# A change to a kernel

A Trainium2 kernel in raw Bass. Each change is traced through the code before it is run; then its result is given, and at the end why.

## The inputs

From the reference program:

~~~python
D_MODEL = 1024
BATCH = 1
SEQ = 1024
DEPTH = 2
DEC_BATCH = 8
DEC_SEQ = 1
PAST_LEN = 1024
PAGE_SIZE = 128
N_A = DEPTH // 2
N_B = DEPTH - N_A
M_HEADS = 4
M_DK = 128
M_DV = 256
M_CHUNK = 64
M_IN = 2 * M_HEADS * M_DK + 2 * M_HEADS * M_DV + 2 * M_HEADS
D_FF = 2816
CONV_W = 3
MLA_HEADS = 16
Q_LORA = 384
KV_LORA = 256
QK_NOPE = 64
QK_ROPE = 32
V_HEAD = 64
ROPE_THETA = 10000.0
Q_BLOCK = 128
ATT_SCALE = (QK_NOPE + QK_ROPE) ** -0.5
EPS = 1e-6
kernel_name = 'yoco_mlstm_mla_convffn_adaln_step'
~~~

The reference program's inputs, by name, type and shape:

~~~text
x_prompt: float32 [1, 1024, 1024]
x_sample: float32 [8, 1, 1024]
state_mlstm_C: float32 [1, 8, 4, 128, 256]
state_mlstm_n: float32 [1, 8, 4, 128]
state_mlstm_m: float32 [1, 8, 4]
state_conv: float32 [2, 8, 2, 2816]
cache_ckv: float32 [80, 128, 256]
cache_kpe: float32 [80, 128, 32]
page_table: int32 [8, 8]
c_prompt: float32 [1, 1024]
c_sample: float32 [8, 1024]
g_norm1: float32 [2, 1024]
g_norm2: float32 [2, 1024]
w_ada: float32 [2, 1024, 6144]
b_ada: float32 [2, 6144]
w_up: float32 [2, 1024, 5632]
w_conv: float32 [2, 3, 2816]
b_conv: float32 [2, 2816]
w_down: float32 [2, 2816, 1024]
w_m_in: float32 [1, 1024, 3080]
b_m_gates: float32 [1, 8]
g_m_head: float32 [1, 4, 256]
w_m_out: float32 [1, 1024, 1024]
g_kv_in: float32 [1024]
w_ada_kv: float32 [1024, 2048]
b_ada_kv: float32 [2048]
w_dkv: float32 [1024, 288]
g_kv: float32 [256]
w_uk: float32 [256, 16, 64]
w_uv: float32 [256, 16, 64]
w_dq: float32 [1, 1024, 384]
g_q: float32 [1, 384]
w_uq: float32 [1, 384, 1536]
w_o: float32 [1, 1024, 1024]
g_final: float32 [1024]
~~~

## The kernel

This version passes the check below. Parts that the changes do not touch are left out, as marked.

~~~python
from contextlib import ExitStack, contextmanager
import concourse.bass as bass
from concourse import mybir
F32 = mybir.dt.float32
F32R = mybir.dt.float32r
I32 = mybir.dt.int32
ALU = mybir.AluOpType
ACT = mybir.ActivationFunctionType
AX = mybir.AxisListType
P = 128
D = 1024
KT = D // P
SEQ = 1024
NS = 8
NT = SEQ + NS
# ... lines 16 to 18 left out
DV = 256
NCK = SEQ // P
NF = 2816 // P
EPS = 1e-6
MH = 16
KVL = 256
ATT_SCALE = float(64 + 32) ** -0.5
# ... lines 26 to 29 left out
G_HEAD, GPH = 4, 3
G_FF = G_HEAD + GPH * HEADS
U_GATES = 0
U_HEAD, UPH = 1, 8
# ... lines 34 to 42 left out
T_HEAD, TPH = 3, 22
# ... lines 44 to 100 left out
class Steps:
    def __init__(self, eng, sem):
        self.eng, self.sem, self.base, self.k, self.i, self.per = eng, sem, 0, 0, None, 0
    def done(self, ins):
        ins.then_inc(self.sem, 1)
        self.k += 1
    def sync(self):
        at = self.base + self.k
        self.eng.wait_ge(self.sem, at if self.i is None else self.i * self.per + at)
    def link(self, ins):
        self.done(ins)
        self.sync()
    @contextmanager
    def loop(self, start, end, per):
        self.base += self.k - start * per
        self.k, self.per = 0, per
        with self.eng.Fori(start, end) as i:
            self.i = i
            yield i
            assert self.k == per, (self.k, per)
        self.base += end * per
# ... lines 122 to 125 left out
def program(nc, t, ctx):
# ... lines 127 to 133 left out
    def flat(T, n, off=0):
        o = 1536 * (T % 2) + off
        return psf[:, o:o + n]
# ... lines 137 to 162 left out
    ident = R("ident", [P, P])
    ones = R("ones", [P, P])
# ... lines 165 to 172 left out
    nbuf_m = R("norm_buf_m", [P, 4160])
# ... lines 174 to 179 left out
    hs = R("h_tokens", [P, NCK, DV + 1])
    o_va = R.at
    va = R("v_aug", [P, NCK, DV + 1])
    o_bc = R.at
    bc = R("row_bcast", [P, 2, NT])
    cs = R("state_s", [P, NS, DV])
    caug = R("state_p", [P, DV + 1])
    ns_ = R("n_s", [P, NS])
    bs = R("emn_s", [P, NS])
# ... lines 189 to 191 left out
    kiw, prod = R("kiw", [P, NS]), R("prod", [P, NS])
    vs = R("v_rows", [NS, DV])
    sd, sh, sq2 = R("s_den", [P, 2, NS]), R("s_h", [P, 2, NS]), R("s_sq", [P, 2, NS])
    sv, hv, hd = R("s_var", [P, 2, NS]), R("h_var", [P, 3, NCK]), R("h_den", [P, 2, NCK])
# ... lines 196 to 199 left out
    rstd_m = Region(o_bc)("rstd_m", [P, NT])
    Q = Region(o_pair)
    g_, li, lf, m_ = (Q(n, [HEADS, NT]) for n in ("gate_g", "gate_li", "gate_lf", "gate_m"))
    Q = Region(o_hs)
    t3 = Q("gate_cols", [96, SEQ])
    rows = Q("gate_rows", [HEADS, 3, NT])
    Q = Region(o_bc + 4128)
    b_ = Q("gate_b", [HEADS, NT])
    Q = Region(o_bc + 8256)
    reset = Q("gate_reset", [HEADS, SEQ])
# ... lines 210 to 217 stand in the diff
             m=m_, b=b_, t3=t3, rows=rows, reset=reset, tmp=tmp,
             act_per=22, dve_per=PER["dve_m"])
    B0 = dict(hnh=hnh_m, hnl=hnl_m, acc=acc_m, rstd=rstd_m,
              sq=nbuf_m[:, 0:2048].rearrange("p (j n) -> p j n", j=2),
              xr=nbuf_m[:, 0:2048].rearrange("p (j n) -> p j n", j=2),
              hf=nbuf_m[:, 2048:4096].rearrange("p (j n) -> p j n", j=2))
    R = Region(LIMIT - 2 * 4 * KT * P)
    hi.append(R("w_hi2", [P, KT, P], F32R))
    lo.append(R("w_lo2", [P, KT, P], F32R))
    R = Region(o_va)
# ... lines 228 to 232 left out
    araw0 = Region(BASE)("ada_raw_start", [P, 4 * G_HEAD, KT, P])
    def ffn_buffers(n):
        R = Region(BASE)
        d = {}
        d["hnh"], d["hnl"] = R(f"hn_head_f{n}", [P, KT, NT], F32R), R(f"hn_rest_f{n}", [P, KT, NT], F32R)
# ... lines 238 to 275 left out
    BL = dict(hnh=hn_L[0], hnl=hn_L[1], acc=acc_l, rstd=rstd_l,
# ... lines 277 to 345 left out
    dve_step = sem("dve_step")
    full = sem("full")
# ... lines 348 to 364 left out
    samp_pe = sem("samp_pe")
    samp_dve = sem("samp_dve")
# ... lines 367 to 370 left out
    hs_ready = sem("hs_ready")
    hho_ready = sem("hho_ready")
    qw_ready = sem("qw_ready")
    dm_ready = sem("dm_ready")
    decay_ready = sem("decay_ready")
    cs_scaled = sem("cs_scaled")
    samp_var = sem("samp_var")
    samp_dev = sem("samp_dev")
# ... lines 379 to 422 left out
    a0_loaded = [sem(f"a0_loaded{g}") for g in range(G_HEAD)]
    free = [sem("free0"), sem("free1")]
    kv_loaded = [sem(f"kv_loaded{j}") for j in range(4)]
    A = Steps(nc.scalar, act_step)
    def fl(eng, T, i=0, tper=0):
        eng.wait_ge(full, T + 1 + i * tper)
    def ev(eng, T, i=0, tper=0):
        eng.wait_ge(free[T % 2], T // 2 + 1 + i * (tper // 2))
    def take(T, i=0, tper=0):
        if not (isinstance(i, int) and T // 2 + i * (tper // 2) == 0):
            nc.tensor.wait_ge(free[T % 2], T // 2 + i * (tper // 2))
    def load_unit(u, i=0, per=0, n=KT):
        if not (isinstance(i, int) and u + i * per < 2):
            nc.sync.wait_ge(w_split, u - 1 + i * per)
        at = u + i * per
        nc.sync.dma_start(raw[u % 2][:, 0:n, :], t["w_units"][bass.ds(at, 1), :, 0:n, :]
                          .rearrange("a p k c -> p (a k) c")).then_inc(w_loaded[u % 2], 16)
    def split_unit(u, i, per, free_fill, tper, n=KT):
        pool, s = nc.gpsimd, ring(u + per)
        pool.wait_ge(w_loaded[u % 2], (u // 2 + 1) * 16 + i * (per // 2 * 16))
        if free_fill is not None:
            fl(pool, free_fill, i, tper)
        pool.tensor_tensor(hi[s][:, 0:n, :], raw[u % 2][:, 0:n, :],
                           ones[:, :].unsqueeze(1).to_broadcast([P, n, P]), ALU.mult).then_inc(w_head, 1)
        pool.wait_ge(w_head, u + 1 + i * per)
        pool.tensor_tensor(lo[s][:, 0:n, :], raw[u % 2][:, 0:n, :], hi[s][:, 0:n, :].bitcast(F32),
                           ALU.subtract).then_inc(w_split, 1)
    def ring(u):
        if u < U_FF0:
            return [0, 1, 0, 1, 0, 0, 1, 0, 3][0 if u == U_GATES else 1 + (u - U_HEAD) % UPH]
        return (u - U_FF0) % 3
    def load_ada(u, i=0, per=0):
        if not (isinstance(i, int) and u + i * per < 4 * G_HEAD + 2):
            nc.sync.wait_ge(a_used, u - 1 + i * per)
        at = u + i * per
        nc.sync.dma_start(araw[u % 2][:, :, :], t["ada_units"][bass.ds(at, 1)]
                          .rearrange("a p k c -> p (a k) c")).then_inc(a_loaded[u % 2], 16)
    def pe_ada_units(g, parts, bank, i=0, per=0, before=None):
        pe = nc.tensor
        if 0 in parts and before is not None:
            pe.wait_ge(a_free, before + i * per)
        for a in parts:
            pe.wait_ge(a_loaded[a % 2], (2 * (g - G_HEAD) + a // 2 + 1) * 16 + i * (per * 32))
            pe_ada_unit(a, bank, araw[a % 2][:, :, :]).then_inc(a_used, 1)
    def pe_ada_unit(a, bank, w):
        for k in range(2):
            kt = 2 * a + k
            q = 32 * (kt % 4)
            mm = nc.tensor.matmul(ps[q:q + 32, bank, :], sc[:, kt * NC9:kt * NC9 + 32],
                                  w[:, 4 * k:4 * k + 4, :].rearrange("p q c -> p (q c)"),
                                  start=(kt < 4), stop=(kt >= 4))
# ... lines 474 to 481 left out
    def dve_ada_rows(g, bank, i=0, per=0):
        nc.vector.wait_ge(a_used, 4 * g + 4 + i * (per * 4))
        nc.vector.tensor_copy(ada_rows[g >= G_FF - 1][:, bank - 6, :], ps[:, bank, :]).then_inc(a_rows, 1)
    def pe_ada_turn(g, bank, i=0, per=0):
        pe = nc.tensor
        pe.wait_ge(a_rows, g + 1 + i * per)
# ... lines 488 to 491 left out
    def dve_ada(g, bank, i=0, per=0):
        dve = nc.vector
        dve.wait_ge(a_turned, g + 1 + i * per)
        at = 4 * g + i * (4 * per)
        dve.tensor_tensor(mod[:, bass.ds(at, 4), :],
                          ps[:, bank, 0:4 * NC9].rearrange("p (n c) -> p n c", c=NC9),
                          b_ada[:, bass.ds(at, 4)].unsqueeze(2).to_broadcast([P, 4, NC9]),
                          ALU.add).then_inc(a_free, 1)
    def products(out, wh, wl, xh, xl, cols, first, last):
        for p_, (w, v) in enumerate(((wh, xh), (wh, xl), (wl, xh))):
            for c, (a, b) in enumerate(cols):
                mm = nc.tensor.matmul(out(c), w, v[:, a:b], start=(first and p_ == 0),
# ... lines 504 to 510 stand in the diff
        for kt in range(KT):
            if wait_k is not None:
                pe.wait_ge(hn_ready, wait_k + kt)
            mm = products(lambda c: slot(T)[:, c, :], hi[s][:, kt, :], lo[s][:, kt, :],
# ... lines 515 to 520 stand in the diff
        pe.wait_ge(w_split, u + 2)
        for g in range(2):
            take(T + g)
        for kt in range(KT):
            pe.wait_ge(hn_ready, wait_k + max(kt, samples))
            for g in range(2):
                mm = products(lambda c: slot(T + g)[:, c, :], hi[s[g]][:, kt, :], lo[s[g]][:, kt, :],
                              xh[:, kt, :], xl[:, kt, :], THIRDS, kt == 0, kt == KT - 1)
                if kt == KT - 1:
                    mm.then_inc(full, 1)
    def pe_down(us, i, per, T, tper, tiles, tile_ready=None):
        nc.tensor.wait_ge(w_split, us[-1] + 1 + i * per)
        for m in range(KT):
            take(T + m, i, tper)
            for j, (u, (xh, xl)) in enumerate(zip(us, tiles)):
                if m == 0 and tile_ready is not None:
                    tile_ready(j)
                mm = products(lambda c: slot(T + m)[:, c, :], hi[ring(u + per)][:, m, :],
                              lo[ring(u + per)][:, m, :], xh, xl, THIRDS, j == 0, j == len(us) - 1)
            mm.then_inc(full, 1)
    def dve_add_down(T, i, tper, gate, tmp):
        dve = nc.vector
        for m in range(KT):
            fl(dve, T + m, i, tper)
# ... lines 545 to 552 left out
            dve.tensor_tensor(tmp[:, m, :], v[:, 2, SEQ - 2 * CH:CH], mod[:, gate + m, 1:NC9],
                              ALU.mult).then_inc(free[(T + m) % 2], 1)
        ev(dve, T + KT - 1, i, tper)
        dve.tensor_tensor(x[:, :, SEQ:NT], x[:, :, SEQ:NT], tmp[:, :, :], ALU.add)\
           .then_inc(x_done, 1)
    def act_squares(n, x_final, B):
        act = nc.scalar
        for k in range(KT):
            x_final(k)
            used = 6 * n + (0 if k < 2 else max(1, k - 2))
            if used:
                act.wait_ge(sq_used, used)
# ... lines 565 to 584 left out
    def pe_total(n, r, T, B):
        pe = nc.tensor
        pe.wait_ge(sq_used, 6 * n + 6)
        take(T)
        for a, b in SUMS[:2]:
            pe.matmul(flat(T, b - a, a), ones[:, :], B["acc"][:, a:b], start=True, stop=False)
        pe.wait_ge(sq_ready, 9 * n + 8)
        for a, b in SUMS[:2]:
            pe.matmul(flat(T, b - a, a), ones[:, :], B["sq"][:, 1, a:b], start=False, stop=True)
        pe.wait_ge(ss_ready, r + 1)
        pe.matmul(flat(T, NS, SEQ), ones[:, :], B["acc"][:, SEQ:NT], start=True, stop=True)\
          .then_inc(full, 1)
    def act_rstd(T, width, dst):
        act = nc.scalar
        A.link(act.activation(ln_now[:, :], ones[:, 0:1], ACT.Ln))
        fl(act, T)
        A.link(act.activation(dst, flat(T, NT), ACT.Ln, scale=1.0 / width, bias=eps[:, 0:1]))
        act.activation(dst, dst, ACT.Exp, scale=-0.5).then_inc(free[T % 2], 1)
    def dve_norm_out(n, T, gain, scale_tile, shift_tile, B, S, used=None, keep=False, between=None):
        dve = nc.vector
        hnh, hnl, xr, hf, rstd = B["hnh"], B["hnl"], B["xr"], B["hf"], B["rstd"]
        S.done(dve.scalar_tensor_tensor(amul[:, :, :], mod[:, scale_tile:scale_tile + KT, :], 1.0,
                                        gn[:, gain, :].unsqueeze(2).to_broadcast([P, KT, NC9]),
                                        ALU.add, ALU.mult))
        if not keep:
            ev(dve, T)
        for k in range(KT + 1):
# ... lines 612 to 616 left out
            if k == (1 if used is None else 4):
                S.link(dve.tensor_tensor(nsm[:, :, :], x[:, :, SEQ:NT],
                                         rstd[:, SEQ:NT].unsqueeze(1).to_broadcast([P, KT, NS]), ALU.mult))
# ... lines 620 to 622 left out
                if used is not None:
                    fl(dve, used)
                    between()
                S.link(dve.tensor_copy(hnh[:, :, SEQ:NT], nsm[:, :, :]))
                dve.tensor_tensor(hnl[:, :, SEQ:NT], nsm[:, :, :], hnh[:, :, SEQ:NT].bitcast(F32),
                                  ALU.subtract).then_inc(hn_ready, 1)
            if k:
                dve.wait_ge(hf_ready, 8 * n + k)
                dve.tensor_tensor(hnl[:, k - 1, 0:SEQ], hf[:, (k - 1) % 2, :],
                                  hnh[:, k - 1, 0:SEQ].bitcast(F32), ALU.subtract)\
                   .then_inc(hn_ready, 1)
    def act_norm_out(n, shift_tile, B, used=None):
        act = nc.scalar
        for k in range(KT):
            if used is not None and k < KT - 1:
                act.wait_ge(hn_used, k + 1)
            elif used is not None:
                fl(act, used)
            act.wait_ge(xr_ready, 8 * n + k + 1)
            if k >= 2:
                act.wait_ge(hn_ready, 9 * n + k - (used is not None and k <= 4))
# ... lines 644 to 647 left out
            act.activation(B["hnh"][:, k, 0:SEQ], B["hf"][:, k % 2, :], ACT.Copy).then_inc(hf_ready, 1)
# ... lines 649 to 651 left out
    def sp_ffn(U, ada, l, F):
        def adas(u, i=0):
            if ada is not None:
# ... lines 655 to 658 left out
        if ada is not None:
            adas(4 * ada)
        fl(nc.sync, (T_N1, T_N3)[l])
# ... lines 662 to 665 left out
        if ada is not None:
            adas(4 * (ada + 1))
        with nc.sync.Fori(1, 11) as i:
            for k in range(6):
                load_unit(U + 4 - 6 + k, i, 6)
                if ada is not None and k in (2, 5):
# ... lines 672 to 684 left out
    def pe_ffn(n, U, T, F, ada):
        pe = nc.tensor
        hnh, hnl, hh, hl = F["hnh"], F["hnl"], F["hh"], F["hl"]
# ... lines 688 to 694 left out
        if ada is not None:
            pe_ada_units(ada + 1, range(2, 4), 7)
        if ada is not None:
# ... lines 698 to 700 left out
        def down(i, per, tper, U2, T2):
            pe.wait_ge(h_ready, base + 2 * i)
            pe_down([U2, U2 + 1], i, per, T2, tper, [(hh[:, f, :], hl[:, f, :]) for f in range(2)])
        with pe.Fori(1, 11) as i:
            for g in range(2):
                pe_up(U + 4 + g - 6, i, 6, T + 4 + g - 12, 12, hnh, hnl)
            if ada is not None:
                pe_ada_units(ada + 2 - 1, range(2), 6, i, 1, ada + 2 - 1)
            down(i, 6, 12, U + 6 - 6, T + 6 - 12)
            if ada is not None:
                pe_ada_units(ada + 2 - 1, range(2, 4), 6, i, 1)
            for g in range(2):
                pe_up(U + 8 + g - 6, i, 6, T + 14 + g - 12, 12, hnh, hnl)
                if ada is not None and g == 0:
                    pe_ada_turn(ada + 2 - 1, 6, i, 1)
        down(11, 0, 0, U + 64, T + 4 + 120)
    def conv_tile(S_dve, F, f, i, T, tper, hbase):
# ... lines 718 to 721 left out
        ev(dve, T, i, tper)
# ... lines 723 to 736 left out
        fl(dve, T + 1, i, tper)
        dve.wait_ge(sil_ready, hbase + 2 * i + f + 1)
        dve.tensor_tensor(ht[:, f, :].rearrange("p (c n) -> p c n", n=CH),
                          si[:, :].rearrange("p (c n) -> p c n", n=CH), slot(T + 1),
                          ALU.mult).then_inc(free[(T + 1) % 2], 1)
# ... lines 742 to 745 left out
    def dve_ffn(S, n, layer, T, F, gate, ada):
# ... lines 747 to 750 left out
        def round_(i, tper, T2, first):
            S.done(dve.tensor_copy(F["cwl"][:, :, :], F["cw"][:, bass.ds(2 * i, 2), :]))
            S.link(dve.tensor_copy(F["cbl"][:, :, :, :], F["cb"][:, bass.ds(2 * i, 2), :, :]))
            conv_tile(S, F, 0, i, T2, tper, hbase)
            if ada is not None and first:
                dve_ada_rows(ada, 6)
            if not first:
                dve_add_down(T2 + 2, i, tper, gate, F["tmp"])
                if ada is not None:
                    dve_ada_rows(ada + 2 - 1, 6, i, 1)
            rest_of_h(F, 0, i, hbase)
            conv_tile(S, F, 1, i, T2 + (2 if first else 10), tper, hbase)
            if ada is not None and first:
# ... lines 764 to 766 left out
            elif ada is not None:
# ... lines 768 to 771 left out
        per = 2 + 14 + 1
        with S.loop(1, 11, per) as i:
# ... lines 774 to 776 left out
        dve.sem_inc(co_ready, 1)
    def act_ffn(n, layer, T, F):
        act = nc.scalar
        hbase = 22 * layer
        def tile(f, i, T2, tper, first):
            if not first:
                act.wait_ge(cv_ready, hbase + 2 * i + f - 1)
            elif layer:
# ... lines 785 to 787 left out
            fl(act, T2, i, tper)
            act.activation(F["aext"][:, f, 2:].rearrange("p (c n) -> p c n", n=CH), slot(T2), ACT.Copy)\
               .then_inc(free[T2 % 2], 1)
            act.wait_ge(cv_ready, hbase + 2 * i + f + 1)
            act.activation(F["sil"][:, :], F["cv"][:, :], ACT.Silu).then_inc(sil_ready, 1)
            ev(act, T2 + 1, i, tper)
            if not first:
                fl(act, T + 13 - 12, i, 12)
# ... lines 796 to 801 left out
    def head_fill(h):
        if isinstance(h, int) and h == 0:
            return lambda k: T_HEAD + k - (k < 3)
        return lambda k: T_HEAD + k
    def sp_mlstm(M):
        sp = nc.sync
        rows, bc, bs = M["rows"], M["bc"], M["bs"]
        for k in range(4):
            load_unit(U_HEAD + k)
            if k:
                for a in range(2):
                    load_ada(4 * G_HEAD + 2 * (k - 1) + a)
# ... lines 814 to 819 left out
        def head_loads(h):
            rs = t["row_scratch"][bass.ds(h, 1)]
            sp.dma_start(bc[:, :, :], rs[:, 0:2, :].to_broadcast([P, 2, NT])).then_inc(head_loaded, 16)
            sp.dma_start(bs[:, :], rs[:, 2, SEQ:NT].to_broadcast([P, NS])).then_inc(head_loaded, 16)
            sp.dma_start(M["cs"][:, :, :], t["state_C"][bass.ds(h, 1)].rearrange("h b d v -> d (h b) v"))\
# ... lines 825 to 827 left out
        def head_outs(h):
            sp.dma_start(t["C_prompt"][bass.ds(h, 1)].rearrange("h d v -> d (h v)"), M["caug"][:, 0:DV])\
              .then_inc(head_out, 16)
            sp.dma_start(t["n_prompt"][bass.ds(h, 1)].rearrange("h d v -> d (h v)"), M["caug"][:, DV:DV + 1])\
              .then_inc(head_out, 16)
            sp.dma_start(t["C_sample"][bass.ds(h, 1)].rearrange("h b d v -> d (h b) v"), M["cs"][:, :, :])\
# ... lines 834 to 836 left out
        def units(h, ks):
            for k in ks:
                load_unit(U_HEAD + k, h, UPH)
        def ada(h, ks):
            for k in ks:
                load_ada(4 * G_HEAD + k, h, 4 * GPH)
# ... lines 843 to 849 left out
        with sp.Fori(1, HEADS) as h:
            units(h, range(2))
            ada(h, range(2))
            sp.wait_ge(head_free, h)
            head_outs(h - 1)
            sp.wait_ge(head_out, 64 * h)
            head_loads(h)
            rest_of_head(h, range(2, 7))
            units(h, [7])
        sp.wait_ge(head_free, HEADS)
# ... lines 860 to 866 stand in the diff
                at = used0 if isinstance(h, int) and h + shift == 0 else used
                split_unit(U_HEAD + shift * UPH + k, h, UPH, at[k] + shift * TPH, TPH)
        split_unit(0, 0, 0, None, 0)
        split_unit(U_HEAD, 0, 0, None, 0)
        split_unit(U_HEAD + 1, 0, 0, T_GATES, 0)
        units(0, range(2, UPH))
        units(0, range(2), 1)
        with nc.gpsimd.Fori(1, HEADS - 1) as h:
            units(h, range(2, UPH))
            units(h, range(2), 1)
        units(HEADS - 1, range(2, UPH))
    def gate_rows(S, M):
# ... lines 879 to 881 left out
        fl(dve, T_GATES)
# ... lines 883 to 885 left out
        dve.tensor_copy(c3(g[:, :]), v[64:64 + HEADS]).then_inc(free[T_GATES % 2], 1)
        ev(dve, T_GATES)
# ... lines 888 to 891 left out
        dve.sem_inc(row_dve, 1)
# ... lines 893 to 904 left out
        S.done(dve.tensor_tensor(ck(rows[:, 1, 0:SEQ]), ck(rows[:, 0, 0:SEQ]),
                                 M["mp"][:, :].unsqueeze(2).to_broadcast([HEADS, NCK, P]), ALU.add))
        S.done(dve.tensor_tensor(rows[:, 0, SEQ:NT], li[:, SEQ:NT], m[:, SEQ:NT], ALU.subtract))
        S.done(dve.tensor_tensor(ck(g[:, 0:SEQ]), ck(t3[0:HEADS, :]),
                                 ck(rows[:, 0, 0:SEQ])[:, :, P - 1:P].to_broadcast([HEADS, NCK, P]),
                                 ALU.add))
        S.sync()
        dve.sem_inc(row_dve, 1)
        fl(dve, T_COLS)
        dve.tensor_copy(M["cols"][:, :, :, :].rearrange("p h q c -> p c q h"),
                        flat(T_COLS, SEQ).rearrange("p (c q z) -> p c q z", c=NCK, z=32)[:, :, 0:3, 0:HEADS])\
           .then_inc(free[T_COLS % 2], 1)
    def act_rows(M, second):
# ... lines 918 to 931 left out
        act.sem_inc(rows_ready, 1)
    def pe_mlstm(M):
        pe = nc.tensor
        hnh, hnl = M["hnh"], M["hnl"]
        pe_up_two(U_GATES, T_GATES, hnh, hnl, 2)
        qT, kT, vT, va, p_, wk, qw, ca, hs = (M[n] for n in ("qT", "kT", "vT", "va", "p", "wk", "qw", "caug", "hs"))
        ck = lambda a, c: a[:, c * P:(c + 1) * P]
        def cols():
            pe.wait_ge(rows_ready, 1)
            take(T_COLS)
            for c in range(NCK):
                mm = pe.transpose(flat(T_COLS, 96, c * P), M["t3"][:, c * P:(c + 1) * P], ident[0:96, 0:96])
            mm.then_inc(full, 1)
        def head(h):
            T = head_fill(h)
            for k in range(4):
                if k or not isinstance(h, int):
                    pe_up(U_HEAD + k, h, UPH, T(k), TPH, hnh, hnl)
                if isinstance(h, int) and k == 2:
                    cols()
                if k == 3:
                    pe_ada_turn(G_HEAD, 6, h, GPH)
                pe_ada_units(G_HEAD + k // 2, range(2 * (k % 2), 2 * (k % 2) + 2), 6 + k // 2, h, GPH,
                             G_HEAD if k == 0 else None)
            for k, src in ((4, kT[:, :]), (5, vT[:, 0, :]), (6, vT[:, 1, :])):
                ev(pe, T(k - 3), h, TPH)
                take(T(k), h, TPH)
                for c in range(NCK):
                    mm = pe.transpose(flat(T(k), P, c * P), ck(src, c), ident[:, :])
                mm.then_inc(full, 1)
            ev(pe, T(0), h, TPH)
            take(T(7), h, TPH)
# ... lines 964 to 999 stand in the diff
                pe.matmul(H, ck(p_, c), va[:, c, :], start=True, stop=False)
                pe.wait_ge(c_upd, 1 + c + 8 * h)
                pe.matmul(flat(T(9), DV + 1, 1024), wk[:, c, :], va[:, c, :], start=True, stop=True)\
# ... lines 1003 to 1016 stand in the diff
                    lambda j: pe.wait_ge(hho_ready, 1 + j + 2 * h))
            pe_ada_turn(G_HEAD + 2, 6, h, GPH)
        head(0)
        with pe.Fori(1, HEADS) as h:
            head(h)
    def act_mlstm(M):
        act = nc.scalar
        act_rows(M, False)
        def head(h):
            T = head_fill(h)
            c3 = lambda a: a.rearrange("p (c n) -> p c n", n=CH)
            def evac(k, dst, func=ACT.Copy, **kw):
                fl(act, T(k), h, TPH)
                act.activation(c3(dst), slot(T(k)), func, **kw).then_inc(free[T(k) % 2], 1)
            evac(0, M["qT"][:, :], scale=float(P) ** -0.5)
            if isinstance(h, int):
                act_rows(M, True)
            evac(1, M["kT"][:, :])
            evac(2, M["vT"][:, 0, :])
            evac(3, M["vT"][:, 1, :])
            act.wait_ge(dm_ready, 1 + h)
            act.activation(M["dm"][:, :, :], M["dm"][:, :, :], ACT.Exp).then_inc(decay_ready, 1)
            fl(act, T(4), h, TPH)
            for c in range(NCK):
                ins = act.activation(M["wk"][:, c, :], flat(T(4), P, c * P), ACT.Copy,
                                     scale=M["colh"][:, 1, c:c + 1])
                if c < NCK - 1:
                    A.done(ins)
                else:
                    ins.then_inc(free[T(4) % 2], 1)
            act.wait_ge(head_loaded, 64 + 64 * h)
            for b in range(NS):
                ins = act.activation(M["cs"][:, b, :], M["cs"][:, b, :], ACT.Copy,
                                     scale=M["bc"][:, 1, SEQ + b:SEQ + b + 1])
                if b < NS - 1:
# ... lines 1052 to 1060 stand in the diff
                    fl(act, T(9), h, TPH)
                A.link(act.activation(M["hs"][:, c, 0:DV], flat(T(9), DV, 512 * (c % 2)), ACT.Square,
                                      accum_out=M["hv"][:, 0, c:c + 1]))
                act.activation(M["hs"][:, c, :], flat(T(9), DV + 1, 512 * (c % 2)), ACT.Copy)\
                   .then_inc(h_free, 1)
            act.activation(M["hv"][:, 1, :], M["hv"][:, 0, :], ACT.Sqrt, scale=1.0 / DV)\
               .then_inc(hsq_ready, 1)
# ... lines 1068 to 1075 stand in the diff
        with A.loop(1, HEADS, M["act_per"]) as h:
            head(h)
    def dve_mlstm(S, M):
        dve = nc.vector
        gate_rows(S, M)
        ev(dve, T_COLS)
        def head(h):
            T = head_fill(h)
            bc, colh, caug, cs, ns = M["bc"], M["colh"], M["caug"], M["cs"], M["ns"]
            dve.wait_ge(head_loaded, 64 + 64 * h)
            S.link(dve.tensor_copy(colh[:, :, :], M["cols"][:, bass.ds(h, 1), :, :]))
            S.done(dve.memset(M["va"][:, :, DV:DV + 1], 1.0))
            dve.memset(caug[:, :], 0.0).then_inc(c_upd, 1)
            for c in range(NCK):
                ins = dve.scalar_tensor_tensor(M["dm"][:, c, :], bc[:, 0, c * P:(c + 1) * P],
                                               colh[:, 0, c:c + 1], M["cmask"][:, :], ALU.add, ALU.min)
                if c < NCK - 1:
                    S.done(ins)
                else:
                    ins.then_inc(dm_ready, 1)
            ev(dve, T(0), h, TPH)
            dve.tensor_tensor(M["qw"][:, :], M["qT"][:, 0:SEQ], bc[:, 1, 0:SEQ], ALU.mult)\
               .then_inc(qw_ready, 1)
            ev(dve, T(1), h, TPH)
            q_s, k_s = M["qT"][:, SEQ:NT], M["kT"][:, SEQ:NT]
            S.done(dve.tensor_tensor(M["kiw"][:, :], k_s, bc[:, 0, SEQ:NT], ALU.mult))
            S.link(dve.tensor_tensor(ns[:, :], ns[:, :], bc[:, 1, SEQ:NT], ALU.mult))
            S.link(dve.tensor_tensor(ns[:, :], ns[:, :], M["kiw"][:, :], ALU.add))
            S.done(dve.tensor_tensor(M["prod"][:, :], ns[:, :], q_s, ALU.mult))
            dve_ada_rows(G_HEAD, 6, h, GPH)
            dve_ada(G_HEAD, 6, h, GPH)
            dve_ada_rows(G_HEAD + 1, 7, h, GPH)
            for j in range(2):
                fl(dve, T(5 + j), h, TPH)
                dve.tensor_copy(M["va"][:, :, j * P:(j + 1) * P],
                                flat(T(5 + j), SEQ).rearrange("p (c n) -> p c n", n=P))\
                   .then_inc(free[T(5 + j) % 2], 1)
            fl(dve, T(7), h, TPH)
# ... lines 1114 to 1150 stand in the diff
                if c < NCK - 1:
                    dve.wait_ge(h_full, c + 1 + 7 * h)
                else:
                    fl(dve, T(9), h, TPH)
                    dve.wait_ge(h_free, NCK + 8 * h)
                w = bc[:, 1, (c + 1) * P - 1:(c + 1) * P]
# ... lines 1157 to 1162 stand in the diff
            S.link(dve.reciprocal(hd[:, 1, :], hd[:, 0, :]))
            dve.wait_ge(hsq_ready, 1 + h)
            S.link(dve.tensor_tensor(hv[:, 1, :], hv[:, 1, :], hd[:, 1, :], ALU.mult))
            dve.tensor_tensor(hv[:, 1, :], hv[:, 1, :], hv[:, 1, :], ALU.mult).then_inc(hvar_ready, 1)
            dve.wait_ge(hdev_ready, 1 + h)
            S.link(dve.reciprocal(hd[:, 0, :], hv[:, 2, :]))
            S.link(dve.tensor_tensor(hd[:, 0, :], hd[:, 0, :], hd[:, 1, :], ALU.mult))
# ... lines 1170 to 1180 stand in the diff
                dve.scalar_tensor_tensor(of[:, j, 0:SEQ], flat(T2, SEQ), M["ghl"][:, j:j + 1],
                                         M["so"][:, j, 0:SEQ], ALU.mult, ALU.mult)\
                   .then_inc(free[T2 % 2], 1)
                ev(dve, T2, h, TPH)
                S.sync()
                dve.sem_inc(of_ready, 1)
                dve.wait_ge(oh_ready, j + 1 + 2 * h)
                dve.tensor_tensor(M["ol"][:, j, :], M["of"][:, j, :], M["oh"][:, j, :].bitcast(F32),
                                  ALU.subtract).then_inc(hho_ready, 1)
            dve_ada_rows(G_HEAD + 2, 6, h, GPH)
            dve.sem_inc(head_free, 1)
            dve.wait_ge(a_free, G_HEAD + 2 + h * GPH)
            dve_add_down(T(14), h, TPH, GT1, M["tmp"])
            dve_ada(G_HEAD + 2, 6, h, GPH)
# ... lines 1195 to 1202 left out
    HALF = [slice(0, 64), slice(64, P)]
# ... lines 1204 to 1206 left out
    def ring_take(step):
        F = AT[step]
# ... lines 1209 to 1224 left out
    def pool_split(name, after):
# ... lines 1226 to 1229 left out
        if after is not None:
            filled(pool, after)
        pool.tensor_tensor(h_, r_, ones[:, :].unsqueeze(1).to_broadcast([P, n, P]), ALU.mult).then_inc(w_head, 1)
# ... lines 1233 to 1236 left out
    def pool_attention(L, N):
        pool = nc.gpsimd
        fl(pool, T_DQ + 2)
# ... lines 1240 to 1244 left out
        def one(tile, r):
            n = r.stop - r.start
            v = ones[r, :].unsqueeze(1).to_broadcast([n, NCK, P])
# ... lines 1248 to 1303 left out
    def ident_row(r):
        return ones[r, :].unsqueeze(1).to_broadcast([r.stop - r.start, NCK, P])
# ... lines 1306 to 1313 left out
    def sp_mla():
# ... lines 1315 to 1317 left out
        for pos, name in enumerate(SPLIT_UNITS):
# ... lines 1319 to 1321 left out
            elif name[0] == "values":
# ... lines 1323 to 1328 left out
    def pe_latent(B, L):
        pe_up_two(U_DKV, T_DKV, B["hnh"], B["hnl"], 9 * 2 + 2)
        pe_up(U_DKV + 2, 0, 0, T_DKV + 2, 0, B["hnh"], B["hnl"], part_used=hn_used)
        pe_up_two(U_DQ, T_DQ, B["hnh"], B["hnl"], 9 * 3 + 2, 2)
        pe_up(U_DQ + 2, 0, 0, T_DQ + 2, 0, B["hnh"], B["hnl"])
        pe = nc.tensor
        for r, T, sums in ((3, T_CKN, L["ck_sum"]), (4, T_QN, L["cq_sum"])):
            pe.wait_ge(ss_ready, r + 1)
            take(T)
            for a, b in SUMS:
                mm = pe.matmul(flat(T, b - a, a), ones[:, :], sums[:, a:b], start=True, stop=True)
            mm.then_inc(full, 1)
    def latent_squares(S, T, raw_, tiles, sums, two):
# ... lines 1342 to 1350 left out
        dve.sem_inc(ss_ready, 1)
    def latent_split(S, T, raw_, tiles, gcol, rstd, xh, xl, first):
# ... lines 1353 to 1361 left out
        dve.sem_inc(lat_split, 1)
    def act_latent_raw(T, raw_, tiles):
        act = nc.scalar
        for k in range(tiles):
            fl(act, T + k)
            act.activation(raw_[:, k, :].rearrange("p (c n) -> p c n", n=CH), slot(T + k), ACT.Copy)\
               .then_inc(free[(T + k) % 2], 1)
    def act_latent_head(T, raw_, tiles, rstd, xh, first):
        act = nc.scalar
        act_rstd(T, tiles * P, rstd)
        for k in range(tiles):
            act.wait_ge(lat_ready, first + k + 1)
            act.activation(xh[:, k, :], raw_[:, k, :], ACT.Copy).then_inc(lat_head, 1)
    def dve_latent(S, B, L):
        dve = nc.vector
        T = T_DKV + 2
        cos, sin, ta, tb = L["cos"], L["sin"], L["ta0"], L["tb0"]
        c3 = lambda a: a.rearrange("p (c n) -> p c n", n=CH)
        def rope_products():
            S.done(dve.tensor_tensor(c3(ta[64:96, :]), slot(T)[64:96], c3(cos[64:96, :]), ALU.mult))
            dve.tensor_tensor(c3(tb[64:96, :]), slot(T)[96:128], c3(sin[96:128, :]), ALU.mult)\
               .then_inc(free[T % 2], 1)
# ... lines 1384 to 1394 left out
        dve.sem_inc(latent_out, 1)
        latent_split(S, T_QN, L["cqr"], 3, lambda k: gn[:, 5, 2 + k:3 + k], L["cq_sum"],
                     L["cqh"], L["cql"], 2)
    def pe_attention(L, N):
# ... lines 1399 to 1413 left out
        def projection(step, part, p):
            split_done(pe, ("heads", p))
            xh, xl = (ckh, ckl) if part == 2 else (cqh, cql)
# ... lines 1417 to 1465 left out
        def turn(h):
# ... lines 1467 to 1469 left out
            pe.transpose(ring_slot(step, P)[0:NCK], N["nm"][:, h % 2, :], ident[:, :]).then_inc(ring_full, 1)
# ... lines 1471 to 1545 left out
    def act_attention(L, N):
# ... lines 1547 to 1553 left out
        act.activation(N["id_r"][:, :], ident[:, :], ACT.Copy).then_inc(att_const, 1)
# ... lines 1555 to 1597 left out
    def dve_attention(S, L, N):
# ... lines 1599 to 1603 left out
        dve.sem_inc(k_rot_rest, 1)
        S.link(dve.tensor_copy(kl[1][ROT[1], :], kl[0][ROT[0], :].bitcast(F32)))
        dve.sem_inc(k_rot_rest, 1)
        def row_inverse(h):
# ... lines 1608 to 1611 left out
            dve.reciprocal(N["rinv"][:, :], ring_slot(step, 512)).then_inc(ring_free[AT[step] % 3], 1)
        def normalize(h):
# ... lines 1614 to 1618 left out
            for half in range(2):
                ins = dve.tensor_tensor(at[HALF[e], :, half, :],
                                        ps[HALF[half], 6 + e, :].rearrange("p (n q) -> p n q", q=P),
                                        N["rinv"][HALF[half], :].rearrange("p (n q) -> p n q", q=P), ALU.mult)
                if half:
                    ins.then_inc(o_free, 1)
# ... lines 1625 to 1642 left out
        def rests(p):
            for e in range(2):
                dve.wait_ge(q_head, 2 * p + e + 1)
                ins = dve.scalar_tensor_tensor(ql[e][HALF[e], :], ring_slot(("queries", p))[HALF[e]], ATT_SCALE,
                                               qh[e][HALF[e], :].bitcast(F32), ALU.mult, ALU.subtract)
                if e:
                    ins.then_inc(ring_free[AT["queries", p] % 3], 1)
                else:
                    S.done(ins)
            for e in range(2):
                dve.wait_ge(k_head, 2 * p + e + 1)
                ins = dve.tensor_tensor(kl[e][HALF[e], :], ring_slot(("keys", p))[HALF[e]],
                                        kh[e][HALF[e], :].bitcast(F32), ALU.subtract)
                if e:
                    ins.then_inc(ring_free[AT["keys", p] % 3], 1)
                else:
                    S.done(ins)
        def rope_samples(p):
# ... lines 1661 to 1668 left out
            dve.sem_inc(smp_dve, 1)
        def evict(step):
            F = AT.get(step)
# ... lines 1672 to 1741 left out
    def pe_two_sequences(hp, i, Z):
        pe = nc.tensor
        for j in range(2):
# ... lines 1745 to 1747 left out
            for a in range(2):
# ... lines 1749 to 1753 left out
                mm.then_inc(full, 1)
            for g in range(NCK):
                mm = pe.transpose(flat(T(2), P, g * P)[0:32], kp[:, g, :], ident[:, :])
            mm.then_inc(full, 1)
        for j in range(2):
# ... lines 1759 to 1769 left out
            mm.then_inc(full, 1)
# ... lines 1771 to 1794 left out
    def pe_samples(Z, L, N):
# ... lines 1796 to 1817 left out
        for m in range(KT):
            u = NMOD + m
            pe.wait_ge(a_loaded[u % 2], (u // 2 + 1 - 2 * G_HEAD) * 16)
# ... lines 1821 to 1824 left out
    def act_samples(Z):
        act = nc.scalar
        c = lambda T, a, i, dst, src: (fl(act, T, i, TS),
                                       act.activation(dst, src, ACT.Copy).then_inc(free[T % 2], 1))
        with act.Fori(0, NS // 4) as i:
            for hp in range(2):
# ... lines 1831 to 1835 left out
                for j in range(2):
                    T = T_SAMP + 8 * hp + 6 + j
                    act.wait_ge(z_nm, 1 + j + 2 * hp + 4 * i)
                    act.activation(Z["pr"][j][:, :], flat(T, SEQ + 1)[0:MH], ACT.Exp, bias=Z["nm"][:, j:j + 1],
                                   accum_out=Z["rs"][:, j:j + 1]).then_inc(free[T % 2], 1)
    def dve_samples(S, Z, L, N):
# ... lines 1842 to 1844 left out
        dve.sem_inc(z_dve, 1)
        dve.wait_ge(z_pe, 2)
        S.link(dve.tensor_copy(Z["ql"][:, :, :, :], ps[:, 6, 0:KVL].rearrange("p (a h b) -> p a b h", a=2, h=MH)))
        with S.loop(0, NS // 4, Z["dve_per"]) as i:
            for hp in range(2):
                for j in range(2):
# ... lines 1851 to 1856 left out
                    dve.sem_inc(z_qb, 1)
# ... lines 1858 to 1862 left out
                for j in range(2):
# ... lines 1864 to 1868 left out
                    dve.sem_inc(z_ptc, 1)
# ... lines 1870 to 1886 left out
        dve.sem_inc(z_dve, 1)
# ... lines 1888 to 1996 left out
    def _(dve):
        S = Steps(dve, dve_step)
        dve.memset(eps[:, :], EPS).then_inc(ones_ready, 1)
        dve.memset(ones[:, :], 1.0).then_inc(ones_ready, 1)
# ... lines 2001 to 2010 left out
        dve.wait_ge(a_free, G_HEAD)
# ... lines 2012 to 2037 left out
def kernel(**a):
# ... lines 2039 to 2076 left out
    for i in range(4):
        for pp in range(2):
            hs = slice(4 * i + 2 * pp, 4 * i + 2 * pp + 2)
# ... lines 2080 to 2149 left out
~~~

## The check

Each version is built for the chip and then run in the instruction-level simulator with its race detector on. The run must end, and the outputs must be finite and agree with the reference within bounds. A version can fail by a data race, a semaphore race, a deadlock, NaN or inf, wrong values, a read of memory that it has not written, or a refusal by the build. The simulator fills memory that was never written with NaN and refuses most reads of bytes that still belong to an earlier tile.

## Change 1, to the kernel above

~~~diff
--- before.py
+++ after.py
@@ -210,8 +210,8 @@
     nb = lambda t_, k, n=SEQ: t_[:, k * n:(k + 1) * n]
     M = dict(hnh=hnh_m, hnl=hnl_m, qT=nbuf_m[:, 0:NT], kT=nbuf_m[:, NT:2 * NT],
              vT=nbuf_m[:, 2 * NT:4 * NT].rearrange("p (j n) -> p j n", j=2),
-             so=nbuf_m[:, 0:2 * NT].rearrange("p (j n) -> p j n", j=2),
-             of=nbuf_m[:, 2 * NT:4 * NT].rearrange("p (j n) -> p j n", j=2),
+             of=nbuf_m[:, 0:2 * NT].rearrange("p (j n) -> p j n", j=2),
+             so=nbuf_m[:, 2 * NT:4 * NT].rearrange("p (j n) -> p j n", j=2),
              dm=dm, p=p_, wk=wk, qw=qw, oh=oh, ol=ol, hs=hs, va=va, bc=bc, cs=cs, caug=caug, ns=ns_,
              bs=bs, cols=cols, colh=colh, cmask=cmask, kiw=kiw, prod=prod, vs=vs, sd=sd, sh=sh,
              sq2=sq2, sv=sv, hv=hv, hd=hd, gh=gh, ghl=ghl, bg=bg, m0=m0, mp=mp, g=g_, li=li, lf=lf,
@@ -504,7 +504,7 @@
                                       stop=(last and p_ == 2))
         return mm
     THIRDS = [(c * CH, (c + 1) * CH) for c in range(3)]
-    def pe_up(u, i, per, T, tper, xh, xl, wait_k=None, part_used=None):
+    def pe_up(u, i, per, T, tper, xh, xl, wait_k=None, part_used=None, between=None):
         pe, s = nc.tensor, ring(u + per)
         pe.wait_ge(w_split, u + 1 + i * per)
         take(T, i, tper)
@@ -515,6 +515,8 @@
                           xh[:, kt, :], xl[:, kt, :], THIRDS, kt == 0, kt == KT - 1)
             if part_used is not None and kt < KT - 1:
                 mm.then_inc(part_used, 1)
+            if between is not None and kt < KT - 1:
+                between(kt)
         mm.then_inc(full, 1)
     def pe_up_two(u, T, xh, xl, wait_k, samples=0):
         pe, s = nc.tensor, (ring(u), ring(u + 1))
@@ -860,7 +862,7 @@
         head_outs(HEADS - 1)
         sp.wait_ge(head_out, 64 * HEADS)
     def pool_mlstm():
-        used = [T_HEAD + f for f in (12 - TPH, -1, 0, 1, 3, 2, 10, 9)]
+        used = [T_HEAD + f for f in (10 - TPH, -1, 0, 1, 3, 2, 8, 9)]
         used0 = [None, T_GATES, head_fill(0)(0), head_fill(0)(1), head_fill(0)(3), head_fill(0)(2)] + used[6:]
         def units(h, ks, shift=0):
             for k in ks:
@@ -964,36 +966,13 @@
             for c in range(NCK):
                 mm = pe.matmul(flat(T(7), P, c * P), ck(kT, c), ck(qT, c), start=True, stop=True)
             mm.then_inc(full, 1)
-            take(T(8), h, TPH)
-            for j in range(2):
-                mm = pe.transpose(flat(T(8), P, 1024 + j * P)[0:NS], vT[:, j, SEQ:NT], ident[:, :])
-            mm.then_inc(samp_pe, 1)
             pe_ada_turn(G_HEAD + 1, 7, h, GPH)
-            for g in range(2):
-                pe.wait_ge(samp_dve, 1 + g + 5 * h)
-                for b in range(4):
-                    bb = 4 * g + b
-                    mm = pe.matmul(flat(T(8), DV, b * DV), ident[0:NS, bb:bb + 1].to_broadcast([NS, P]),
-                                   M["vs"][:, :], start=True, stop=True)
-                mm.then_inc(samp_pe, 1)
-            pe.wait_ge(samp_dve, 4 + 5 * h)
-            pe.matmul(flat(T(8), NS, 1024), ones[:, :], M["prod"][:, :], start=True, stop=True)
-            for j in range(2):
-                for b in range(NS):
-                    o = 1024 + NS + j * NS + b
-                    mm = pe.matmul(flat(T(8), 1, o), M["cs"][:, b, j * P:(j + 1) * P],
-                                   qT[:, SEQ + b:SEQ + b + 1], start=True, stop=True)
-            mm.then_inc(samp_pe, 1)
-            pe.wait_ge(samp_dve, 5 + 5 * h)
-            for j in range(2):
-                mm = pe.matmul(flat(T(8), NS, 1024 + 64), ones[:, :], M["sq2"][:, j, :],
-                               start=(j == 0), stop=(j == 1))
-            mm.then_inc(full, 1)
-            for k in (4, 5, 6, 7):
-                ev(pe, T(k), h, TPH)
-            pe.wait_ge(qw_ready, 1 + h)
-            take(T(9), h, TPH)
-            for c in range(NCK):
+            def chunk(c):
+                if c == 0:
+                    for k in (4, 5, 6, 7):
+                        ev(pe, T(k), h, TPH)
+                    pe.wait_ge(qw_ready, 1 + h)
+                    take(T(9), h, TPH)
                 if c >= 2:
                     pe.wait_ge(h_free, c - 1 + 8 * h)
                 H = flat(T(9), DV + 1, 512 * (c % 2))
@@ -1003,14 +982,53 @@
                   .then_inc(c_full, 1)
                 mm = pe.matmul(H, ck(qw, c), ca[:, :], start=False, stop=True)
                 mm.then_inc(full if c == NCK - 1 else h_full, 1)
+            def sample_values():
+                take(T(11), h, TPH)
+                for j in range(2):
+                    mm = pe.transpose(flat(T(11), P, 1024 + j * P)[0:NS], vT[:, j, SEQ:NT], ident[:, :])
+                mm.then_inc(samp_pe, 1)
+            def sample_rows(g):
+                pe.wait_ge(samp_dve, 1 + g + 5 * h)
+                for b in range(4):
+                    bb = 4 * g + b
+                    mm = pe.matmul(flat(T(11), DV, b * DV), ident[0:NS, bb:bb + 1].to_broadcast([NS, P]),
+                                   M["vs"][:, :], start=True, stop=True)
+                mm.then_inc(samp_pe, 1)
+            def sample_products():
+                pe.wait_ge(samp_dve, 4 + 5 * h)
+                pe.matmul(flat(T(11), NS, 1024), ones[:, :], M["prod"][:, :], start=True, stop=True)
+                for j in range(2):
+                    for b in range(NS):
+                        o = 1024 + NS + j * NS + b
+                        mm = pe.matmul(flat(T(11), 1, o), M["cs"][:, b, j * P:(j + 1) * P],
+                                       qT[:, SEQ + b:SEQ + b + 1], start=True, stop=True)
+                mm.then_inc(samp_pe, 1)
+            def beside_o0(kt):
+                if kt:
+                    chunk(kt - 1)
+            def beside_o1(kt):
+                if kt == 0:
+                    sample_values()
+                elif kt in (1, 3):
+                    sample_rows(kt // 2)
+                elif kt == 5:
+                    sample_products()
+            pe_up(U_HEAD + 4, h, UPH, T(8), TPH, hnh, hnl, between=beside_o0)
+            pe_ada_units(G_HEAD + 2, range(2), 6, h, GPH, G_HEAD + 1)
+            chunk(NCK - 2)
+            chunk(NCK - 1)
+            pe_up(U_HEAD + 5, h, UPH, T(10), TPH, hnh, hnl, between=beside_o1)
+            pe_ada_units(G_HEAD + 2, range(2, 4), 6, h, GPH)
+            pe.wait_ge(samp_dve, 5 + 5 * h)
             for j in range(2):
-                pe_up(U_HEAD + 4 + j, h, UPH, T(10 + 2 * j), TPH, hnh, hnl)
-                pe_ada_units(G_HEAD + 2, range(2 * j, 2 * j + 2), 6, h, GPH, G_HEAD + 1 if j == 0 else None)
-                take(T(11 + 2 * j), h, TPH)
-                if j == 0:
-                    pe.wait_ge(hs_ready, 1 + h)
+                mm = pe.matmul(flat(T(11), NS, 1024 + 64), ones[:, :], M["sq2"][:, j, :],
+                               start=(j == 0), stop=(j == 1))
+            mm.then_inc(full, 1)
+            pe.wait_ge(hs_ready, 1 + h)
+            for j in range(2):
+                take(T(12 + j), h, TPH)
                 for c in range(NCK):
-                    mm = pe.transpose(flat(T(11 + 2 * j), P, c * P), hs[:, c, j * P:(j + 1) * P], ident[:, :])
+                    mm = pe.transpose(flat(T(12 + j), P, c * P), hs[:, c, j * P:(j + 1) * P], ident[:, :])
                 mm.then_inc(full, 1)
             pe_down([U_HEAD + 6, U_HEAD + 7], h, UPH, T(14), TPH,
                     [(M["oh"][:, j, :], M["ol"][:, j, :]) for j in range(2)],
@@ -1052,9 +1070,9 @@
                     A.done(ins)
                 else:
                     ins.then_inc(cs_scaled, 1)
-            act.wait_ge(samp_var, 1 + h)
-            act.activation(M["sv"][:, 1, :], M["sv"][:, 0, :], ACT.Sqrt).then_inc(samp_dev, 1)
             for c in range(NCK):
+                if c == NCK - 2:
+                    evac(8, M["so"][:, 0, :], ACT.Sigmoid)
                 if c < NCK - 1:
                     act.wait_ge(h_full, c + 1 + 7 * h)
                 else:
@@ -1068,8 +1086,10 @@
             act.wait_ge(hvar_ready, 1 + h)
             act.activation(M["hv"][:, 2, :], M["hv"][:, 1, :], ACT.Sqrt, bias=eps[:, 0:1])\
                .then_inc(hdev_ready, 1)
+            evac(10, M["so"][:, 1, :], ACT.Sigmoid)
+            act.wait_ge(samp_var, 1 + h)
+            act.activation(M["sv"][:, 1, :], M["sv"][:, 0, :], ACT.Sqrt).then_inc(samp_dev, 1)
             for j in range(2):
-                evac(10 + 2 * j, M["so"][:, j, :], ACT.Sigmoid)
                 act.wait_ge(of_ready, j + 1 + 2 * h)
                 act.activation(M["oh"][:, j, :], M["of"][:, j, :], ACT.Copy).then_inc(oh_ready, 1)
         head(0)
@@ -1114,37 +1134,7 @@
             dve.wait_ge(decay_ready, 1 + h)
             dve.tensor_tensor(M["p"][:, :], flat(T(7), SEQ), M["dm"][:, :, :].rearrange("p c n -> p (c n)"),
                               ALU.mult).then_inc(free[T(7) % 2], 1)
-            dve.wait_ge(samp_pe, 1 + 4 * h)
-            dve.tensor_copy(M["vs"][:, :], flat(T(8), DV, 1024)[0:NS]).then_inc(samp_dve, 1)
             dve_ada(G_HEAD + 1, 7, h, GPH)
-            dve.wait_ge(cs_scaled, 1 + h)
-            for g in range(2):
-                dve.wait_ge(samp_pe, 2 + g + 4 * h)
-                for b in range(4):
-                    bb = 4 * g + b
-                    ins = dve.scalar_tensor_tensor(cs[:, bb, :], flat(T(8), DV, b * DV),
-                                                   M["kiw"][:, bb:bb + 1], cs[:, bb, :], ALU.mult, ALU.add)
-                    if b < 3:
-                        S.done(ins)
-                    else:
-                        ins.then_inc(samp_dve, 1)
-            S.sync()
-            dve.sem_inc(samp_dve, 1)
-            dve.wait_ge(samp_pe, 4 + 4 * h)
-            sd, sh = M["sd"], M["sh"]
-            S.link(dve.tensor_copy(sd[:, 1, :], flat(T(8), NS, 1024)))
-            S.link(dve.scalar_tensor_tensor(sd[:, 0, :], sd[:, 1, :], -1.0, sd[:, 1, :], ALU.mult, ALU.max))
-            S.link(dve.tensor_tensor(sd[:, 0, :], sd[:, 0, :], M["bs"][:, :], ALU.max))
-            S.link(dve.reciprocal(sd[:, 1, :], sd[:, 0, :]))
-            S.link(dve.tensor_tensor(sh[:, :, :], flat(T(8), 2 * NS, 1024 + NS)
-                                     .rearrange("p (j b) -> p j b", b=NS),
-                                     sd[:, 1:2, :].to_broadcast([P, 2, NS]), ALU.mult))
-            dve.tensor_tensor(M["sq2"][:, :, :], sh[:, :, :], sh[:, :, :], ALU.mult).then_inc(samp_dve, 1)
-            fl(dve, T(8), h, TPH)
-            dve.tensor_scalar(M["sv"][:, 0, :], flat(T(8), NS, 1024 + 64), 1.0 / DV, EPS, ALU.mult, ALU.add)\
-               .then_inc(samp_var, 1)
-            dve.wait_ge(samp_dev, 1 + h)
-            dve.reciprocal(sd[:, 1, :], M["sv"][:, 1, :]).then_inc(free[T(8) % 2], 1)
             for c in range(NCK):
                 dve.wait_ge(c_full, c + 1 + 8 * h)
                 dve.wait_ge(c_upd, c + 1 + 8 * h)
@@ -1157,6 +1147,21 @@
                 dve.scalar_tensor_tensor(caug[:, :], caug[:, :], w, flat(T(9), DV + 1, 1024),
                                          ALU.mult, ALU.add)\
                    .then_inc(c_upd if c < NCK - 1 else free[T(9) % 2], 1)
+            dve.wait_ge(samp_pe, 1 + 4 * h)
+            dve.tensor_copy(M["vs"][:, :], flat(T(11), DV, 1024)[0:NS]).then_inc(samp_dve, 1)
+            dve.wait_ge(cs_scaled, 1 + h)
+            for g in range(2):
+                dve.wait_ge(samp_pe, 2 + g + 4 * h)
+                for b in range(4):
+                    bb = 4 * g + b
+                    ins = dve.scalar_tensor_tensor(cs[:, bb, :], flat(T(11), DV, b * DV),
+                                                   M["kiw"][:, bb:bb + 1], cs[:, bb, :], ALU.mult, ALU.add)
+                    if b < 3:
+                        S.done(ins)
+                    else:
+                        ins.then_inc(samp_dve, 1)
+            S.sync()
+            dve.sem_inc(samp_dve, 1)
             hs, hd, hv = M["hs"], M["hd"], M["hv"]
             S.link(dve.scalar_tensor_tensor(hd[:, 0, :], hs[:, :, DV], -1.0, hs[:, :, DV], ALU.mult, ALU.max))
             S.link(dve.tensor_tensor(hd[:, 0, :], hd[:, 0, :], colh[:, 2, :], ALU.max))
@@ -1170,11 +1175,26 @@
             dve.tensor_tensor(hs[:, :, 0:DV], hs[:, :, 0:DV],
                               hd[:, 0, :].unsqueeze(2).to_broadcast([P, NCK, DV]), ALU.mult)\
                .then_inc(hs_ready, 1)
+            dve.wait_ge(samp_pe, 4 + 4 * h)
+            sd, sh = M["sd"], M["sh"]
+            S.link(dve.tensor_copy(sd[:, 1, :], flat(T(11), NS, 1024)))
+            S.link(dve.scalar_tensor_tensor(sd[:, 0, :], sd[:, 1, :], -1.0, sd[:, 1, :], ALU.mult, ALU.max))
+            S.link(dve.tensor_tensor(sd[:, 0, :], sd[:, 0, :], M["bs"][:, :], ALU.max))
+            S.link(dve.reciprocal(sd[:, 1, :], sd[:, 0, :]))
+            S.link(dve.tensor_tensor(sh[:, :, :], flat(T(11), 2 * NS, 1024 + NS)
+                                     .rearrange("p (j b) -> p j b", b=NS),
+                                     sd[:, 1:2, :].to_broadcast([P, 2, NS]), ALU.mult))
+            dve.tensor_tensor(M["sq2"][:, :, :], sh[:, :, :], sh[:, :, :], ALU.mult).then_inc(samp_dve, 1)
+            fl(dve, T(11), h, TPH)
+            dve.tensor_scalar(M["sv"][:, 0, :], flat(T(11), NS, 1024 + 64), 1.0 / DV, EPS, ALU.mult, ALU.add)\
+               .then_inc(samp_var, 1)
+            dve.wait_ge(samp_dev, 1 + h)
+            dve.reciprocal(sd[:, 1, :], M["sv"][:, 1, :]).then_inc(free[T(11) % 2], 1)
             S.link(dve.tensor_tensor(sh[:, :, :], sh[:, :, :], sd[:, 1:2, :].to_broadcast([P, 2, NS]), ALU.mult))
             S.link(dve.tensor_copy(M["ghl"][:, :], M["gh"][:, bass.ds(h, 1), :]))
             for j in range(2):
-                of, T2 = M["of"], T(11 + 2 * j)
-                ev(dve, T(10 + 2 * j), h, TPH)
+                of, T2 = M["of"], T(12 + j)
+                ev(dve, T(8 + 2 * j), h, TPH)
                 S.done(dve.scalar_tensor_tensor(of[:, j, SEQ:NT], sh[:, j, :], M["ghl"][:, j:j + 1],
                                                 M["so"][:, j, SEQ:NT], ALU.mult, ALU.mult))
                 fl(dve, T2, h, TPH)
~~~

### Trace

1. The diff, hunk by hunk.
   - Map `M`: `of` moves to `nbuf_m[:, 0:2*NT]` (the bytes of `qT`, `kT`), and `so` moves to `nbuf_m[:, 2*NT:4*NT]` (the bytes of `vT`).
   - `pe_up`: a `between(kt)` callback for kt 0..6.
   - `pool_mlstm`: `used[0]` 12-TPH → 10-TPH, and `used[6]` 10 → 8.
   - PE head: the sample fill moves from T(8) to T(11). The o projections become T(8) and T(10). Chunks run inside T(8), sample work runs inside T(10), and the hs transposes become T(12), T(13).
   - ACT head: `evac(8, so[:,0])` at c == 6, `evac(10, so[:,1])` after `hdev_ready`; the sample Sqrt moves later.
   - DVE head: the sample blocks move after the chunk loop and after `hs_ready`; `T2` becomes T(12+j), and `ev` uses T(8+2j).

2. Fill numbers. T_HEAD = 3, so for k ≥ 3, T(k) = 3 + k in every head: T(8)=11, T(9)=12, T(10)=13, T(11)=14, T(12)=15, T(13)=16. `flat` places fill T at 1536*(T%2), three 512-word banks. The odd fills are T(8), T(10), T(12); the even ones T(9), T(11), T(13). Interleaved fills therefore use different banks, and no `start=True` of one clears the bits of the other.

3. Is `full` still incremented in fill order? In T(8), kt=0 does nothing and kt=1..6 run chunks 0..5, which end on `h_full`. Then T(8) increments `full` to 12 (h=0). `chunk(6)` and `chunk(7)` follow, and the latter makes 13. T(10) makes 14, the sq2 matmuls make 15 for T(11), and the transposes make 16 and 17. The order holds.

4. Ring slots. By the ring list, unit 4 is in slot 0, unit 5 in slot 1, unit 6 in slot 0, unit 7 in slot 3, and the next head's unit 0 in slot 1. Unit 6 replaces unit 4, last used at T(8), and `used[6]` is 8. The next unit 0 replaces unit 5, last used at T(10), and `used[0]` is 10-TPH. Both match. Unit 7 keeps 9; what else lies under slot 3 is left out.

5. Deadlock around T(8) and T(9)? Chunk 5 waits `h_free` ≥ 4, and ACT reaches 6 before c == 6. There `evac(8)` waits `full` ≥ 12, which PE gives after chunk 5 without needing anything further from ACT. Chunk 7 waits `h_free` ≥ 6, already met. ACT's c=6 and c=7 then follow. No cycle.

6. Deadlock around T(10) and T(11)? `take(T(10))` needs free[1] ≥ 6, given by `evac(8)`. `take(T(11))` needs free[0] ≥ 7, given by DVE's last `caug` update. DVE then gives `samp_dve` 1, 2, 3, 4 in turn against `samp_pe` 1, 2, 3. `sample_products` needs 4, and DVE has issued it before its wait on `hsq_ready`. ACT's `evac(10)` needs T(10) full, which waits on none of ACT's later work. `samp_dve` 5 precedes the sq2 matmuls, and the `samp_var`/`samp_dev` pair closes. No cycle shows. The ada units on PE keep their order relative to units 4 and 5; SP's `rest_of_head` is left out.

7. Step counts. ACT's printed `A` increments stay at 7 for wk, 7 for cs and 8 for the Square links, 22 in all, as `act_per=22` asks. The DVE blocks move with their `S.done` and `S.link` calls unchanged, so the loop assertion is not disturbed.

8. `of` over `qT`/`kT`: may a write land before a last read? `sample_products` reads `qT[:, SEQ+b:SEQ+b+1]` and ends in `samp_pe` 4. DVE waits `samp_pe` ≥ 4 + 4*h, and later writes `of[:, j, SEQ:NT]`. The T(7) matmuls read `qT` and `kT` before `fl(dve, T(7))`, and qw and prod are DVE's own earlier work, covered by the later `S.link` and `S.sync` waits that DVE passes before it writes `of`. For the next head, PE passes `hho_ready` in `pe_down` before filling T(0), which ACT's write to `qT` waits on. This alias is ordered and its old contents are dead.

9. `so` over `vT`: are the old contents dead too? `vT` and `so` have the same slice and rearrange, so `so[:, 0, :]` is exactly `vT[:, 0, :]`, columns 2*NT to 3*NT.
   - Readers of `vT`: the transposes into T(5) and T(6), reading `ck(src, c)` over columns 0..1023, and `sample_values`, reading `vT[:, j, SEQ:NT]`, columns 1024..1031.
   - The first pair is finished before T(8) is full.
   - `sample_values` now runs at kt == 0 of T(10), after chunk 7.

10. Does `evac(8)` touch the sample columns? `evac` writes `c3(dst)` with `dst = M["so"][:, 0, :]`, of width NT = 1032 in three pieces of CH. It covers columns 1024..1031, so the v samples of half j=0 are replaced by sigmoid values.

11. Can `sample_values` come first on any schedule? `pe_up(U_HEAD + 5, ..., T(10), ...)` begins with `take(T(10))`, waiting for free[1] ≥ 6 (h=0), the count that `evac(8)` completes with its `then_inc(free[T(k) % 2], 1)`. Its kt=0 products and `sample_values` follow in PE program order. Also, `take(T(11))` waits for the DVE update after `wait_ge(h_free, NCK + 8*h)`, and ACT's increments 7 and 8 follow `evac(8)`. The read is always after the overwrite. For h=1 the same counts shift by 11 per parity and 8. This is an ordered stale alias, not a race.

12. Is j=1 spared? `evac(10)` writes `so[:, 1, :]` after T(10) is full, and the j=1 transpose is issued during T(10). The Trainium skill's tensor engine page says matmuls start and complete in program order, so half 1 is read intact.

13. The effect. DVE copies the transposed rows to `vs`, whose columns 0..127 hold sigmoid of the o gate instead of v. The row matmuls broadcast them, and `cs[:, bb, :]` gets `kiw` times them. `C_sample` goes out from `cs`, and the sample heads h use `cs` as well. All of it is finite, since sigmoid lies between 0 and 1. The bytes are written and belong to the same `nbuf_m` allocation, so no uninitialised read is raised.

14. Remaining places. The sq2 matmul's `start` in bank 2 clears bits, not data, by the PSUM page, and DVE has read the earlier columns before `samp_dve` 5. Row group g=1 overwrites columns 0..1023 after `samp_dve` 2, which follows DVE's reads of g=0. The T(12) and T(13) takes wait for `evac(10)` and for DVE's reciprocal. Each closes.

15. Weighing. The overwrite of `vT[:, 0, SEQ:NT]` before its only sample read is certain in all four heads and on every schedule, and semaphores order it. Neither the race detector nor the deadlock check has cause to stop first. The forecast is finite but wrong sample state and sample tokens, half of the value columns being affected.

Verdict before the run: it gives wrong values (chance of passing: 4 in 100).

### Result

The version failed with a data race.

~~~text
RaceCondition: Single-core race (core 0)
READ(s_den_93) without proper synchronization with prior op WRITE(s_den_93) which is DVE instruction #113, but this READ is only synchronized with DVE instructions through #112.
Prior Instruction I-12687 : DVE Reciprocal wait:S[samp_dev]>=1 out=[dt.float32@s_den_93_set+8:[[16, 128], [1, 8]]] in=[dt.float32@s_var_96_set+8:[[16, 128], [1, 8]]]  update:S[free0]++1
Current Instruction I-12688 : DVE TensorTensor out=[dt.float32@s_h_94_set:[[16, 128], [1, 16]]] in=[dt.float32@s_h_94_set:[[16, 128], [1, 16]], dt.float32@s_den_93_set+8:[[16, 128], [0, 2], [1, 8]]] op=AluOpType.mult  update:S[dve_step]++1
~~~

## Trying a fix

The message names DVE's `reciprocal` into `sd[:, 1, :]`, instruction #113, and the following `tensor_tensor`, which reads those bytes while synchronized only through #112. The reciprocal increments `free0`, not `dve_step`, so no wait before `S.link` covers it. The change removed the chunk loop that separated the two. A wait on fill T(11)'s release is needed there.

A second fault stands behind it, found by steps 9 to 11: `evac(8, ...)` overwrites `vT` half 0 before `sample_values` reads it. `so` half 0 must lie on bytes dead by T(8). Those are `kT`'s; `qT` is still read by `sample_products`. The order kT, vT, qT puts `so` over kT and vT half 0, and `of` over vT half 1 and qT, without moving any instruction.

~~~diff
--- before.py
+++ after.py
@@ -209,8 +209,8 @@
     reset = Q("gate_reset", [HEADS, SEQ])
     nb = lambda t_, k, n=SEQ: t_[:, k * n:(k + 1) * n]
-    M = dict(hnh=hnh_m, hnl=hnl_m, qT=nbuf_m[:, 0:NT], kT=nbuf_m[:, NT:2 * NT],
-             vT=nbuf_m[:, 2 * NT:4 * NT].rearrange("p (j n) -> p j n", j=2),
-             of=nbuf_m[:, 0:2 * NT].rearrange("p (j n) -> p j n", j=2),
-             so=nbuf_m[:, 2 * NT:4 * NT].rearrange("p (j n) -> p j n", j=2),
+    M = dict(hnh=hnh_m, hnl=hnl_m, qT=nbuf_m[:, 3 * NT:4 * NT], kT=nbuf_m[:, 0:NT],
+             vT=nbuf_m[:, NT:3 * NT].rearrange("p (j n) -> p j n", j=2),
+             of=nbuf_m[:, 2 * NT:4 * NT].rearrange("p (j n) -> p j n", j=2),
+             so=nbuf_m[:, 0:2 * NT].rearrange("p (j n) -> p j n", j=2),
              dm=dm, p=p_, wk=wk, qw=qw, oh=oh, ol=ol, hs=hs, va=va, bc=bc, cs=cs, caug=caug, ns=ns_,
              bs=bs, cols=cols, colh=colh, cmask=cmask, kiw=kiw, prod=prod, vs=vs, sd=sd, sh=sh,
@@ -1191,4 +1191,5 @@
             dve.wait_ge(samp_dev, 1 + h)
             dve.reciprocal(sd[:, 1, :], M["sv"][:, 1, :]).then_inc(free[T(11) % 2], 1)
+            ev(dve, T(11), h, TPH)
             S.link(dve.tensor_tensor(sh[:, :, :], sh[:, :, :], sd[:, 1:2, :].to_broadcast([P, 2, NS]), ALU.mult))
             S.link(dve.tensor_copy(M["ghl"][:, :], M["gh"][:, bass.ds(h, 1), :]))
~~~

Fill T(11) is 14, so the new wait is `free[0]` at 8 in head 0, reached exactly by the reciprocal; T(13) increments it later. `so` half 0 follows all reads of `kT`, half 1 follows the T(10) transposes, and `of` follows `samp_pe` 4. The remaining risk is an alias of `nbuf_m` in left-out lines, since `qT` now overlays `hf` in head 0, though `hn_ready` 9 precedes it. Step counts are unchanged. Passing is likely. Chance of passing: 84 in 100.

The patched version passed the check.

The check confirms that the wait ends the reported race, and the outputs agree with the reference; the patched version was not run on a chip. It cures the fault and moves no instruction. The layout hunk was never tested alone. "The change removed the chunk loop" is inexact: the change moved it ahead of the sample block.

## Why change 1 failed

The deciding rule comes from the Trainium skill's VectorE page: the pipeline drain does not make a same-engine read-after-write safe, and stale reads were measured on trn2 between adjacent instructions without a semaphore. A chip is therefore exposed as well; this pair was not run there.

Before the change, later `c_upd` waits in the chunk loop and `S.link` waits protected the pair.

For the aliased bytes, ordering is no cure when the overwrite comes before the last read; the old contents must be dead.

The trace in hindsight. Step 7 checked only counts: "The DVE blocks move with their `S.done` and `S.link` calls unchanged". It did not check which waits the move took away from the reciprocal, whose increment goes to `free` and not to `dve_step`. Step 14 then used that increment for PE's `take` without asking how DVE's own next line learns of it. The hunk prints the two lines side by side with no wait between, which was enough to see the race.

Step 15's "Neither the race detector nor the deadlock check has cause to stop first" is therefore false.

The overwrite that steps 9 to 11 found stands in the printed code, but no run showed its wrong values: the race stopped the check first, and the patched version mends both. Its new layout keeps each old content until its last read, so the pass is consistent with those steps without proving them.

To carry over. When a block of DVE code moves, check for each result that a wait or an explicit drain still stands between its writer and its reader, and that a wait there covers the writer's increment or the increment of a later DVE compute instruction. Look first at writers that increment something other than the engine's step semaphore: `S.sync` covers these only through a later step.
